# A change to a kernel

A Trainium2 kernel in Tile. Each change is traced through the code before it is run; then its result is given, and at the end why.

## The reference

~~~python
import numpy as np
def setup_inputs():
    batch, m, k, n = 16, 512, 1024, 768
    return {
        "x": np.random.randn(batch, m, k).astype(np.float32),
        "weight": np.random.randn(k, n).astype(np.float32),
        "bias": np.random.randn(n).astype(np.float32),
        "residual": np.random.randn(batch, m, n).astype(np.float32),
    }
def reference(x: np.ndarray, weight: np.ndarray, bias: np.ndarray,
              residual: np.ndarray) -> np.ndarray:
    return (np.matmul(x, weight) + bias + residual).astype(np.float32)
import numpy as _np_drawn
_drawn = setup_inputs
def setup_inputs():
    _np_drawn.random.seed(127224572)
    return _drawn()
~~~

## The kernel

This version passes the check below.

~~~python
from contextlib import ExitStack
import concourse.bass as bass
import concourse.tile as tile
from concourse import mybir
from concourse.bass import ts
from concourse.masks import make_identity
from concourse._compat import with_exitstack
FP32 = mybir.dt.float32
BF16 = mybir.dt.bfloat16
P = 128
QUAD = 32
J = 16
XR = 16
RR = 32
HEAD = 3
XT_N = 4
XB_N = 4
WARM = 12
EARLY_END = 14
TMP_ROW = 16
W_ROW = 14
ADDS = [10, 14, 3, 2, 4, 15, 11, 1, 5, 13, 7, 6, 12, 9, 0, 8]
HEAD_ORDER = [('cast', 0, 'v'), ('cast', 1, 's'), ('tr', 0), ('tr', 1), ('wc', 0, 0, 's'), ('wc', 0, 1, 'g'),
 ('warm', 3), ('mm', 0, 0), ('mm', 1, 0), ('cast', 2, 'sv'), ('cast', 3, 'sv'), ('warm', 3),
 ('tr', 2), ('tr', 3), ('wc', 1, 0, 's'), ('wc', 1, 1, 'v'), ('mm', 2, 0), ('mm', 0, 1),
 ('mm', 1, 1), ('mm', 2, 1), ('wc', 2, 0, 's'), ('wc', 2, 1, 'v'), ('mm', 0, 2), ('mm', 1, 2),
 ('mm', 2, 2), ('wc', 3, 0, 's'), ('wc', 3, 1, 'v'), ('bias',), ('cast', 4, 'sv'), ('mm', 0, 3),
 ('fin', 0), ('mm', 1, 3), ('mm', 2, 3)]
ORDER = [('x', 0, 0, 2), ('w', 0, 0, 2), ('x', 0, 2, 4), ('w', 1, 0, 2), ('b', 0, 0, 0), ('w', 2, 0, 2),
 ('w', 3, 0, 2), ('x', 0, 4, 6), ('x', 0, 6, 10), ('r', 0, 0, 6), ('x', 0, 10, 14),
 ('r', 0, 6, 16), ('x', 0, 14, 16), ('x', 1, 0, 6), ('r', 1, 0, 6), ('x', 1, 6, 16),
 ('r', 1, 6, 16), ('s', 0, 0, 16), ('x', 2, 0, 6), ('r', 2, 0, 6), ('x', 2, 6, 16),
 ('r', 2, 6, 16), ('s', 1, 0, 16), ('x', 3, 0, 6), ('r', 3, 0, 7), ('x', 3, 6, 16),
 ('r', 3, 7, 16), ('s', 2, 0, 16), ('s', 3, 0, 10), ('s', 3, 10, 11, 104), ('s', 3, 11, 13),
 ('s', 3, 13, 14), ('s', 3, 14, 15), ('c', 3, 15, 0), ('c', 3, 15, 1)]
LAST = [(0, 512), (512, 256)]
@with_exitstack
def kernel_body(
    ctx: ExitStack,
    tc: tile.TileContext,
    x: bass.AP,
    weight: bass.AP,
    bias: bass.AP,
    residual: bass.AP,
    out: bass.AP,
):
    nc = tc.nc
    x2d = x.flatten_outer_dims()
    res2d = residual.flatten_outer_dims()
    out2d = out.flatten_outer_dims()
    M, K = x2d.shape
    N = weight.shape[1]
    n_q = K // (2 * P)
    n_t = M // P
    n_s = n_t // J
    chunks = [(0, 512), (512, N - 512)]
    x_d = x2d.rearrange("(S p j) k -> S p j k", p=P, j=J)
    res_d = res2d.rearrange("(S p j) n -> S p j n", p=P, j=J)
    out_d = out2d.rearrange("(S p j) n -> S p j n", p=P, j=J)
    w_d = weight.rearrange("(q p e) n -> p q e n", p=P, e=2)
    sb = ctx.enter_context(tc.tile_pool(name="sb", bufs=1))
    ps = ctx.enter_context(tc.tile_pool(name="ps", bufs=1, space=bass.MemoryType.PSUM))
    def fixed(pool, name, n, shape, dt):
        return [pool.tile(shape, dt, name=f"{name}", tag=f"{name}{i}", bufs=1) for i in range(n)]
    (X,) = fixed(sb, "x_tile", 1, [P, XR, K], FP32)
    (R,) = fixed(sb, "ro", 1, [P, RR, N], FP32)
    XB = fixed(sb, "xb", XB_N, [P, K], BF16)
    XT = fixed(sb, "xt", XT_N, [P, n_q, P, 2], BF16)
    PO = fixed(ps, "psum_o", HEAD, [P, N], FP32)
    PT = fixed(ps, "pt", 2, [P, n_q, P], FP32)
    (w_sb,) = fixed(sb, "w_sb", 1, [P, n_q, 2, N], BF16)
    (bias_sb,) = fixed(sb, "bias_sb", 1, [P, N], FP32)
    (bias_row,) = fixed(sb, "bias_row", 1, [P, N], FP32)
    (ident,) = fixed(sb, "ident", 1, [P, P], FP32)
    (warm,) = fixed(sb, "warm", 1, [P, 512], BF16)
    (warm_a,) = fixed(sb, "warm_a", 1, [1, 2], FP32)
    K_ = tc.keep_in_program_order
    w_st = R[:, W_ROW:W_ROW + 2 * n_q, :]
    done = set()
    queue = list(ORDER)
    def pump():
        while queue:
            kind, S, j0, j1, *cut = queue[0]
            if kind == "c":
                need = [("outc", j1)]
            elif kind in ("w", "b"):
                need = []
            elif kind == "x":
                need = [("cast", t - XR) for t in range(J * S + j0, J * S + j1) if t >= XR]
            elif kind == "r":
                need = [("store", t - RR) for t in range(J * S + j0, J * S + j1) if t >= RR]
                rows = [t % RR for t in range(J * S + j0, J * S + j1)]
                if S < RR // J and any(W_ROW <= r < W_ROW + 2 * n_q for r in rows):
                    need.append(("wcast", n_q - 1))
                if S < RR // J:
                    need += [("add", t) for t in range(EARLY_END) if TMP_ROW + t in rows]
            else:
                need = [("out", J * S + j) for j in range(j0, j1)]
            if not all(n in done for n in need):
                return
            queue.pop(0)
            if kind == "b":
                K_(nc.sync.dma_start(
                    out=bias_row.rearrange("(g p) n -> g p n", p=QUAD)[:, 0, :],
                    in_=bias[None, :].to_broadcast([P // QUAD, N]),
                ))
                continue
            if kind == "w":
                K_(nc.sync.dma_start(out=w_st[:, 2 * S + j0:2 * S + j1, :], in_=w_d[:, S, j0:j1, :]))
                continue
            if kind == "x":
                K_(nc.sync.dma_start(out=X[:, (J * S + j0) % XR:(J * S + j0) % XR + j1 - j0, :], in_=x_d[S, :, j0:j1, :]))
            elif kind == "r":
                K_(nc.sync.dma_start(out=R[:, (J * S + j0) % RR:(J * S + j0) % RR + j1 - j0, :], in_=res_d[S, :, j0:j1, :]))
            else:
                n0, nl = (0, N) if kind == "s" else LAST[j1]
                j1 = j1 if kind == "s" else j0 + 1
                edges = [0, *cut, P]
                for p0, p1 in zip(edges, edges[1:]):
                    K_(nc.sync.dma_start(
                        out=out_d[S, p0:p1, j0:j1, n0:n0 + nl],
                        in_=R[p0:p1, (J * S + j0) % RR:(J * S + j0) % RR + j1 - j0, n0:n0 + nl],
                    ))
                done.update(("store", J * S + j) for j in range(j0, j1))
            done.update((kind, J * S + j) for j in range(j0, j1))
    def mark(*what):
        done.add(what)
        pump()
    def cast(t, how="s"):
        if t < n_t:
            assert ("x", t) in done, t
            src, dst = X[:, t % XR, :], XB[t % XB_N]
            if how == "sv":
                K_(nc.scalar.copy(out=dst[:, 0:K // 2], in_=src[:, 0:K // 2]))
                K_(nc.vector.tensor_copy(out=dst[:, K // 2:K], in_=src[:, K // 2:K]))
            else:
                K_((nc.scalar.copy if how == "s" else nc.vector.tensor_copy)(out=dst, in_=src))
            mark("cast", t)
    def transp(t):
        if t < n_t:
            words = XB[t % XB_N].bitcast(FP32)
            pt = PT[t % 2]
            for q in range(n_q):
                K_(nc.tensor.transpose(out=pt[:, q, :], in_=words[:, ts(q, P)], identity=ident))
            K_(nc.vector.tensor_copy(
                out=XT[t % XT_N].rearrange("p q m e -> p (q m e)"),
                in_=pt.rearrange("p q m -> p (q m)").bitcast(BF16),
            ))
    def mm(t, n0, nl, q, e):
        K_(nc.tensor.matmul(
            PO[t % HEAD][:, n0:n0 + nl], lhsT=XT[t % XT_N][:, q, :, e],
            rhs=w_sb[:, q, e, n0:n0 + nl],
            start=(q == 0 and e == 0), stop=(q == n_q - 1 and e == 1),
        ))
    def row(t, n0=0, nl=N):
        return R[:, t % RR, n0:n0 + nl]
    def tmp(t):
        return R[:, TMP_ROW + t, :]
    adds = list(ADDS) + list(range(max(ADDS) + 1, n_t))
    def pool_adds(upto):
        for t in [t for t in adds if t <= upto]:
            if ("r", t) not in done or (t < EARLY_END and ("fin", t) not in done):
                return
            adds.remove(t)
            r = row(t)
            if t < EARLY_END:
                K_(nc.gpsimd.tensor_add(out=r, in0=r, in1=tmp(t)))
                mark("add", t)
                mark("out", t)
            else:
                K_(nc.gpsimd.tensor_add(out=r, in0=r, in1=bias_sb))
                mark("add", t)
    def finish(t):
        p = PO[t % HEAD]
        if t < EARLY_END:
            K_(nc.vector.tensor_add(out=tmp(t), in0=p, in1=bias_sb))
            mark("fin", t)
        else:
            assert ("add", t) in done, t
            K_(nc.vector.tensor_add(out=row(t), in0=p, in1=row(t)))
            mark("out", t)
    K_(nc.vector.memset(warm, 0.0))
    K_(nc.gpsimd.memset(bias_row, 0.0))
    K_(nc.vector.memset(warm_a, 0.0))
    K_(nc.scalar.copy(out=warm_a, in_=warm_a))
    make_identity(nc, ident)
    for _ in range(WARM):
        K_(nc.tensor.matmul(PO[0][:, 0:512], lhsT=warm[:, 0:P], rhs=warm, start=True, stop=True))
    def bias_rows():
        K_(nc.vector.stream_shuffle(out=bias_sb, in_=bias_row, mask=[0] * QUAD))
    pump()
    for kind, *a in HEAD_ORDER:
        if kind == "bias":
            bias_rows()
        elif kind == "cast":
            cast(*a)
        elif kind == "fin":
            finish(a[0])
        elif kind == "warm":
            for _ in range(a[0]):
                K_(nc.tensor.matmul(PO[HEAD - 1][:, 0:512], lhsT=warm[:, 0:P], rhs=warm, start=True, stop=True))
        elif kind == "tr":
            transp(a[0])
        elif kind == "wc":
            q, e, eng = a
            copy = {"v": nc.vector.tensor_copy, "s": nc.scalar.copy, "g": nc.gpsimd.tensor_copy}[eng]
            K_(copy(out=w_sb[:, q, e, :], in_=w_st[:, 2 * q + e, :]))
            if (q, e) == (n_q - 1, 1):
                mark("wcast", q)
        else:
            for e in range(2):
                for n0, nl in chunks:
                    mm(a[0], n0, nl, a[1], e)
    pump()
    for t in range(HEAD - 1):
        if ("fin", t) not in done:
            finish(t)
        pool_adds(t)
    for t in range(HEAD, n_t):
        cast(t + 2)
        pool_adds(t + 1)
        transp(t + 1)
        if t < n_t - 1:
            for q in range(n_q):
                for e in range(2):
                    for n0, nl in chunks:
                        mm(t, n0, nl, q, e)
        finish(t - 1)
        pool_adds(t + 1)
    t = n_t - 1
    for i, (n0, nl) in enumerate(LAST):
        p = PO[(t - 2 * (i % 2)) % HEAD][:, 512 * (i // 2):512 * (i // 2) + nl]
        for q in range(n_q):
            for e in range(2):
                K_(nc.tensor.matmul(
                    p, lhsT=XT[t % XT_N][:, q, :, e], rhs=w_sb[:, q, e, n0:n0 + nl],
                    start=(q == 0 and e == 0), stop=(q == n_q - 1 and e == 1),
                ))
        K_(nc.vector.tensor_add(out=row(t, n0, nl), in0=p, in1=row(t, n0, nl)))
        mark("outc", i)
    mark("out", t)
    pump()
    assert not queue, queue
_INS = ['x', 'weight', 'bias', 'residual']
_OUTS = [((16, 512, 768), 'float32')]
def kernel(**inputs):
    import numpy as _np
    import concourse.bacc as _bacc
    import concourse.tile as _tile
    from concourse import mybir as _mybir
    from concourse.bass_utils import run_bass_kernel_spmd as _run
    nc = _bacc.Bacc("TRN2", target_bir_lowering=False, num_devices=1)
    arrays, args = {}, []
    for name in _INS:
        a = _np.ascontiguousarray(inputs[name])
        if a.dtype.kind in "iu":
            a = a.astype(_np.int64)
        arrays[f"in_{name}_dram"] = a
        args.append(nc.dram_tensor(f"in_{name}_dram", a.shape, _mybir.dt.from_np(a.dtype), kind="ExternalInput").ap())
    for i, (shape, dtype) in enumerate(_OUTS):
        dt = _mybir.dt.from_np(_np.dtype(dtype))
        args.append(nc.dram_tensor(f"out_{i}_dram", shape, dt, kind="ExternalOutput").ap())
    with _tile.TileContext(nc) as tc:
        kernel_body(tc, *args)
    r = _run(nc, [arrays], core_ids=[0])
    got = tuple(r.results[0][f"out_{i}_dram"] for i in range(len(_OUTS)))
    return got[0]
~~~

## The check

Each version is built for the chip and then run in the instruction-level simulator with its race detector on. The run must end, and the outputs must be finite and agree with the reference within bounds. A version can fail by a data race, a semaphore race, a deadlock, NaN or inf, wrong values, a read of memory that it has not written, or a refusal by the build. The simulator fills memory that was never written with NaN and refuses most reads of bytes that still belong to an earlier tile. Tile gives a tile its slot at its first write; tiles of one tag take their slots in the order in which the code first writes them, while other ready work may be reordered; a deadlock over slots is found when the kernel is built. The race detector takes semaphore waits and drains, with what follows from them, as order. Queue order serves between TensorE's matmuls and transposes, except in the row-tile case below; on another engine it does not order a compute instruction's write after an earlier compute instruction's read, whatever the distance. It also counts as data races, when nothing orders them, two engines on one PSUM bank and 32-partition quadrant, reads included; two matmuls from different row tiles of one tiling mode into one bank and quadrant; and two Pool instructions in which different Q7 cores both read or both write the same 16 partitions, the cores being counted from each operand's start partition. A wait on an engine's compute instruction covers its earlier compute instructions. Most reads of SBUF or PSUM bytes last written under another tensor's name are refused, padding included.

## Change 1, to the kernel above

~~~diff
--- before.py
+++ after.py
@@ -3,7 +3,6 @@
 import concourse.tile as tile
 from concourse import mybir
 from concourse.bass import ts
-from concourse.masks import make_identity
 from concourse._compat import with_exitstack
 FP32 = mybir.dt.float32
 BF16 = mybir.dt.bfloat16
@@ -34,6 +33,66 @@
  ('r', 3, 7, 16), ('s', 2, 0, 16), ('s', 3, 0, 10), ('s', 3, 10, 11, 104), ('s', 3, 11, 13),
  ('s', 3, 13, 14), ('s', 3, 14, 15), ('c', 3, 15, 0), ('c', 3, 15, 1)]
 LAST = [(0, 512), (512, 256)]
+class Program:
+    def __init__(self, tc):
+        nc = tc.nc
+        self.nc, self.tc = nc, tc
+        self.engines = {"pe": nc.tensor, "dve": nc.vector, "act": nc.scalar, "pool": nc.gpsimd, "sp": nc.sync}
+        self.ops, self.writer, self.readers = [], {}, {}
+    def add(self, eng, emit, rd=(), wr=(), dma=False):
+        deps = {self.writer[k] for k in (*rd, *wr) if k in self.writer}
+        for k in wr:
+            deps.update(self.readers.get(k, ()))
+        n = len(self.ops)
+        for k in rd:
+            self.readers.setdefault(k, set()).add(n)
+        for k in wr:
+            self.writer[k], self.readers[k] = n, set()
+        self.ops.append((eng, emit, deps - {n}, dma))
+    def emit(self):
+        ops, known = self.ops, {e: {} for e in self.engines}
+        lane, count, snap, waits = [], {}, [], []
+        for n, (eng, _, deps, dma) in enumerate(ops):
+            mine = (n, 0) if dma else (eng, count.setdefault(eng, 0) + 1)
+            if not dma:
+                count[eng] += 1
+            seen = known[eng]
+            need = {}
+            for d in deps:
+                f, i = lane[d]
+                if (f != eng or eng == "pool") and seen.get(f, -1) < i and i > need.get(f, (-1, 0))[0]:
+                    need[f] = (i, d)
+            need = {
+                f: (i, d) for f, (i, d) in need.items()
+                if not any(snap[d2].get(f, -1) >= i for g, (_, d2) in need.items() if g != f)
+            }
+            for f, (i, d) in need.items():
+                for g, v in (*snap[d].items(), (f, i)):
+                    if seen.get(g, -1) < v:
+                        seen[g] = v
+            waits.append([d for _, d in need.values()])
+            lane.append(mine)
+            own = dict(seen)
+            own[mine[0]] = mine[1]
+            snap.append(own)
+        told = {d for w in waits for d in w}
+        sems = {e: self.tc.alloc_semaphore(f"done_{e}") for e in self.engines if e != "sp"}
+        total, mark = dict.fromkeys(self.engines, 0), {}
+        for n, (eng, emit, _, dma) in enumerate(ops):
+            e = self.engines[eng]
+            for d in waits[n]:
+                e.wait_ge(*mark[d])
+            if emit is None:
+                continue
+            ins = emit(e)
+            if dma:
+                sem = self.tc.alloc_semaphore(f"landed_{n}")
+                mark[n] = (sem, 16)
+                ins.then_inc(sem, 16)
+            elif n in told:
+                total[eng] += 1
+                mark[n] = (sems[eng], total[eng])
+                ins.then_inc(sems[eng], 1)
 @with_exitstack
 def kernel_body(
     ctx: ExitStack,
@@ -52,7 +111,6 @@
     N = weight.shape[1]
     n_q = K // (2 * P)
     n_t = M // P
-    n_s = n_t // J
     chunks = [(0, 512), (512, N - 512)]
     x_d = x2d.rearrange("(S p j) k -> S p j k", p=P, j=J)
     res_d = res2d.rearrange("(S p j) n -> S p j n", p=P, j=J)
@@ -74,10 +132,16 @@
     (ident,) = fixed(sb, "ident", 1, [P, P], FP32)
     (warm,) = fixed(sb, "warm", 1, [P, 512], BF16)
     (warm_a,) = fixed(sb, "warm_a", 1, [1, 2], FP32)
-    K_ = tc.keep_in_program_order
     w_st = R[:, W_ROW:W_ROW + 2 * n_q, :]
+    prog = Program(tc)
+    op = prog.add
+    def rows(a, b, cs=range(len(chunks))):
+        return [("R", r % RR, c) for r in range(a, b) for c in cs]
+    def dma(dst, src, rd, wr):
+        op("sp", lambda e: e.dma_start(out=dst, in_=src), rd, wr, dma=True)
     done = set()
     queue = list(ORDER)
+    stores = []
     def pump():
         while queue:
             kind, S, j0, j1, *cut = queue[0]
@@ -89,69 +153,88 @@
                 need = [("cast", t - XR) for t in range(J * S + j0, J * S + j1) if t >= XR]
             elif kind == "r":
                 need = [("store", t - RR) for t in range(J * S + j0, J * S + j1) if t >= RR]
-                rows = [t % RR for t in range(J * S + j0, J * S + j1)]
-                if S < RR // J and any(W_ROW <= r < W_ROW + 2 * n_q for r in rows):
+                at = [t % RR for t in range(J * S + j0, J * S + j1)]
+                if S < RR // J and any(W_ROW <= r < W_ROW + 2 * n_q for r in at):
                     need.append(("wcast", n_q - 1))
                 if S < RR // J:
-                    need += [("add", t) for t in range(EARLY_END) if TMP_ROW + t in rows]
+                    need += [("add", t) for t in range(EARLY_END) if TMP_ROW + t in at]
             else:
                 need = [("out", J * S + j) for j in range(j0, j1)]
             if not all(n in done for n in need):
                 return
             queue.pop(0)
+            t0, nj = J * S + j0, j1 - j0
             if kind == "b":
-                K_(nc.sync.dma_start(
-                    out=bias_row.rearrange("(g p) n -> g p n", p=QUAD)[:, 0, :],
-                    in_=bias[None, :].to_broadcast([P // QUAD, N]),
-                ))
+                dma(bias_row.rearrange("(g p) n -> g p n", p=QUAD)[:, 0, :],
+                    bias[None, :].to_broadcast([P // QUAD, N]), [], ["bias_row"])
                 continue
             if kind == "w":
-                K_(nc.sync.dma_start(out=w_st[:, 2 * S + j0:2 * S + j1, :], in_=w_d[:, S, j0:j1, :]))
+                dma(w_st[:, 2 * S + j0:2 * S + j1, :], w_d[:, S, j0:j1, :], [],
+                    rows(W_ROW + 2 * S + j0, W_ROW + 2 * S + j1))
                 continue
             if kind == "x":
-                K_(nc.sync.dma_start(out=X[:, (J * S + j0) % XR:(J * S + j0) % XR + j1 - j0, :], in_=x_d[S, :, j0:j1, :]))
+                dma(X[:, t0 % XR:t0 % XR + nj, :], x_d[S, :, j0:j1, :], [],
+                    [("X", t % XR) for t in range(t0, t0 + nj)])
             elif kind == "r":
-                K_(nc.sync.dma_start(out=R[:, (J * S + j0) % RR:(J * S + j0) % RR + j1 - j0, :], in_=res_d[S, :, j0:j1, :]))
+                dma(R[:, t0 % RR:t0 % RR + nj, :], res_d[S, :, j0:j1, :], [], rows(t0, t0 + nj))
             else:
                 n0, nl = (0, N) if kind == "s" else LAST[j1]
+                cs = range(len(chunks)) if kind == "s" else [j1]
                 j1 = j1 if kind == "s" else j0 + 1
                 edges = [0, *cut, P]
                 for p0, p1 in zip(edges, edges[1:]):
-                    K_(nc.sync.dma_start(
-                        out=out_d[S, p0:p1, j0:j1, n0:n0 + nl],
-                        in_=R[p0:p1, (J * S + j0) % RR:(J * S + j0) % RR + j1 - j0, n0:n0 + nl],
-                    ))
+                    dma(out_d[S, p0:p1, j0:j1, n0:n0 + nl],
+                        R[p0:p1, t0 % RR:t0 % RR + j1 - j0, n0:n0 + nl], rows(t0, t0 + j1 - j0, cs), [("out", len(stores))])
+                    stores.append(("out", len(stores)))
                 done.update(("store", J * S + j) for j in range(j0, j1))
             done.update((kind, J * S + j) for j in range(j0, j1))
     def mark(*what):
         done.add(what)
         pump()
+    def copy(eng, dst, src, rd, wr):
+        op(eng, lambda e: (e.copy if eng == "act" else e.tensor_copy)(out=dst, in_=src), rd, wr)
+    def plus(eng, dst, a, b, rd, wr):
+        op(eng, lambda e: e.tensor_add(out=dst, in0=a, in1=b), rd, wr)
+    def fill(eng, dst, v, wr):
+        op(eng, lambda e: e.memset(dst, v), [], [wr])
     def cast(t, how="s"):
         if t < n_t:
             assert ("x", t) in done, t
-            src, dst = X[:, t % XR, :], XB[t % XB_N]
+            src, dst, h = X[:, t % XR, :], XB[t % XB_N], K // 2
+            rd, wr = [("X", t % XR)], [("XB", t % XB_N, i) for i in range(2)]
             if how == "sv":
-                K_(nc.scalar.copy(out=dst[:, 0:K // 2], in_=src[:, 0:K // 2]))
-                K_(nc.vector.tensor_copy(out=dst[:, K // 2:K], in_=src[:, K // 2:K]))
+                copy("act", dst[:, 0:h], src[:, 0:h], rd, wr[:1])
+                copy("dve", dst[:, h:K], src[:, h:K], rd, wr[1:])
             else:
-                K_((nc.scalar.copy if how == "s" else nc.vector.tensor_copy)(out=dst, in_=src))
+                copy("act" if how == "s" else "dve", dst, src, rd, wr)
             mark("cast", t)
     def transp(t):
         if t < n_t:
-            words = XB[t % XB_N].bitcast(FP32)
-            pt = PT[t % 2]
+            words, pt = XB[t % XB_N].bitcast(FP32), PT[t % 2]
             for q in range(n_q):
-                K_(nc.tensor.transpose(out=pt[:, q, :], in_=words[:, ts(q, P)], identity=ident))
-            K_(nc.vector.tensor_copy(
-                out=XT[t % XT_N].rearrange("p q m e -> p (q m e)"),
-                in_=pt.rearrange("p q m -> p (q m)").bitcast(BF16),
+                op("pe", lambda e, q=q: e.transpose(out=pt[:, q, :], in_=words[:, ts(q, P)], identity=ident),
+                   [("XB", t % XB_N, 2 * q // n_q), "ident"], [("PT", t % 2)])
+            copy("dve", XT[t % XT_N].rearrange("p q m e -> p (q m e)"),
+                 pt.rearrange("p q m -> p (q m)").bitcast(BF16), [("PT", t % 2)], [("XT", t % XT_N)])
+    def times(po, lhsT, rhs, first, final, rd, wr):
+        def emit(e):
+            return e.add_instruction(mybir.InstMatmult(
+                name=nc.get_next_instruction_name(),
+                ins=[e.lower_ap(rhs), e.lower_ap(lhsT, for_matmul_weights=True)], outs=[e.lower_ap(po)],
+                start_tensor_calc=first, stop_tensor_calc=final,
+                tile_size=(P, P), tile_position=(0, 0), ldweights=False,
             ))
-    def mm(t, n0, nl, q, e):
-        K_(nc.tensor.matmul(
-            PO[t % HEAD][:, n0:n0 + nl], lhsT=XT[t % XT_N][:, q, :, e],
-            rhs=w_sb[:, q, e, n0:n0 + nl],
-            start=(q == 0 and e == 0), stop=(q == n_q - 1 and e == 1),
-        ))
+        op("pe", emit, rd, wr)
+    def mm(t, q, e, parts, po, wr):
+        lhsT, rd = XT[t % XT_N][:, q, :, e], [("XT", t % XT_N)]
+        op("pe", lambda g: g.ldweights(lhsT), rd)
+        for n0, nl, to in parts:
+            times(po[:, to:to + nl], lhsT, w_sb[:, q, e, n0:n0 + nl], q == 0 and e == 0, q == n_q - 1 and e == 1,
+                  [*rd, ("w", q, e)], [wr])
+    def mm_all(t, qs):
+        for q in qs:
+            for e in range(2):
+                mm(t, q, e, [(n0, nl, n0) for n0, nl in chunks], PO[t % HEAD], ("PO", t % HEAD))
     def row(t, n0=0, nl=N):
         return R[:, t % RR, n0:n0 + nl]
     def tmp(t):
@@ -162,55 +245,57 @@
             if ("r", t) not in done or (t < EARLY_END and ("fin", t) not in done):
                 return
             adds.remove(t)
-            r = row(t)
+            r, rk = row(t), rows(t, t + 1)
             if t < EARLY_END:
-                K_(nc.gpsimd.tensor_add(out=r, in0=r, in1=tmp(t)))
+                plus("pool", r, r, tmp(t), rk + rows(TMP_ROW + t, TMP_ROW + t + 1), rk)
                 mark("add", t)
                 mark("out", t)
             else:
-                K_(nc.gpsimd.tensor_add(out=r, in0=r, in1=bias_sb))
+                plus("pool", r, r, bias_sb, rk + ["bias"], rk)
                 mark("add", t)
     def finish(t):
-        p = PO[t % HEAD]
+        p, pk = PO[t % HEAD], ("PO", t % HEAD)
         if t < EARLY_END:
-            K_(nc.vector.tensor_add(out=tmp(t), in0=p, in1=bias_sb))
+            plus("dve", tmp(t), p, bias_sb, [pk, "bias"], rows(TMP_ROW + t, TMP_ROW + t + 1))
             mark("fin", t)
         else:
             assert ("add", t) in done, t
-            K_(nc.vector.tensor_add(out=row(t), in0=p, in1=row(t)))
+            plus("dve", row(t), p, row(t), [pk] + rows(t, t + 1), rows(t, t + 1))
             mark("out", t)
-    K_(nc.vector.memset(warm, 0.0))
-    K_(nc.gpsimd.memset(bias_row, 0.0))
-    K_(nc.vector.memset(warm_a, 0.0))
-    K_(nc.scalar.copy(out=warm_a, in_=warm_a))
-    make_identity(nc, ident)
-    for _ in range(WARM):
-        K_(nc.tensor.matmul(PO[0][:, 0:512], lhsT=warm[:, 0:P], rhs=warm, start=True, stop=True))
-    def bias_rows():
-        K_(nc.vector.stream_shuffle(out=bias_sb, in_=bias_row, mask=[0] * QUAD))
+    def dummies(n, i):
+        for _ in range(n):
+            op("pe", lambda e: e.matmul(PO[i][:, 0:512], lhsT=warm[:, 0:P], rhs=warm, start=True, stop=True),
+               ["warm"], [("PO", i)])
+    fill("dve", warm, 0.0, "warm")
+    fill("dve", warm_a, 0.0, "warm_a")
+    fill("dve", bias_row, 0.0, "bias_row")
+    copy("act", warm_a, warm_a, ["warm_a"], ["warm_a"])
+    fill("pool", ident, 0.0, "ident")
+    op("pool", lambda e: e.affine_select(
+        out=ident, in_=ident, compare_op=mybir.AluOpType.not_equal, fill=1.0, base=0,
+        pattern=[[-1, P]], channel_multiplier=1,
+    ), ["ident"], ["ident"])
+    dummies(WARM, 0)
     pump()
     for kind, *a in HEAD_ORDER:
         if kind == "bias":
-            bias_rows()
+            op("dve", lambda e: e.stream_shuffle(out=bias_sb, in_=bias_row, mask=[0] * QUAD), ["bias_row"], ["bias"])
         elif kind == "cast":
             cast(*a)
         elif kind == "fin":
             finish(a[0])
         elif kind == "warm":
-            for _ in range(a[0]):
-                K_(nc.tensor.matmul(PO[HEAD - 1][:, 0:512], lhsT=warm[:, 0:P], rhs=warm, start=True, stop=True))
+            dummies(a[0], HEAD - 1)
         elif kind == "tr":
             transp(a[0])
         elif kind == "wc":
             q, e, eng = a
-            copy = {"v": nc.vector.tensor_copy, "s": nc.scalar.copy, "g": nc.gpsimd.tensor_copy}[eng]
-            K_(copy(out=w_sb[:, q, e, :], in_=w_st[:, 2 * q + e, :]))
+            r = W_ROW + 2 * q + e
+            copy({"v": "dve", "s": "act", "g": "pool"}[eng], w_sb[:, q, e, :], w_st[:, 2 * q + e, :], rows(r, r + 1), [("w", q, e)])
             if (q, e) == (n_q - 1, 1):
                 mark("wcast", q)
         else:
-            for e in range(2):
-                for n0, nl in chunks:
-                    mm(a[0], n0, nl, a[1], e)
+            mm_all(a[0], [a[1]])
     pump()
     for t in range(HEAD - 1):
         if ("fin", t) not in done:
@@ -221,26 +306,23 @@
         pool_adds(t + 1)
         transp(t + 1)
         if t < n_t - 1:
-            for q in range(n_q):
-                for e in range(2):
-                    for n0, nl in chunks:
-                        mm(t, n0, nl, q, e)
+            mm_all(t, range(n_q))
         finish(t - 1)
         pool_adds(t + 1)
     t = n_t - 1
     for i, (n0, nl) in enumerate(LAST):
-        p = PO[(t - 2 * (i % 2)) % HEAD][:, 512 * (i // 2):512 * (i // 2) + nl]
+        b = (t - 2 * i) % HEAD
         for q in range(n_q):
             for e in range(2):
-                K_(nc.tensor.matmul(
-                    p, lhsT=XT[t % XT_N][:, q, :, e], rhs=w_sb[:, q, e, n0:n0 + nl],
-                    start=(q == 0 and e == 0), stop=(q == n_q - 1 and e == 1),
-                ))
-        K_(nc.vector.tensor_add(out=row(t, n0, nl), in0=p, in1=row(t, n0, nl)))
+                mm(t, q, e, [(n0, nl, 0)], PO[b], ("PO", b))
+        plus("dve", row(t, n0, nl), PO[b][:, 0:nl], row(t, n0, nl), [("PO", b)] + rows(t, t + 1, [i]), rows(t, t + 1, [i]))
         mark("outc", i)
     mark("out", t)
     pump()
     assert not queue, queue
+    op("sp", None, stores)
+    with tc.tile_critical():
+        prog.emit()
 _INS = ['x', 'weight', 'bias', 'residual']
 _OUTS = [((16, 512, 768), 'float32')]
 def kernel(**inputs):
~~~

### Trace

**Step 1. The hunks, in order.**
- Import of `make_identity` dropped.
- `Program`: records ops with read and write keys, derives waits, and allocates `done_pe/dve/act/pool` plus one `landed_n` per DMA.
- `n_s` removed.
- `K_` replaced by `op`, `rows`, `dma`, `stores`. Keys are `("R", row, chunk)`.
- `pump`: same DMAs with keys on `X`, `R`, `bias_row`, `out`.
- `cast`, `transp`: keys `("XB", slot, half)`, `("PT", i)`, `("XT", slot)`.
- `times`, `mm`, `mm_all`: one `ldweights` followed by matmuls with `ldweights=False` into `PO`.
- `pool_adds`, `finish`: keys on `R` rows, `"bias"`, `PO`.
- Prologue: the `bias_row` memset moves from Pool to DVE; `ident` is built inline.
- Tail: `b = (t - 2*i) % HEAD`, a final SP wait on `stores`, and everything emitted inside `tc.tile_critical()`.

**Step 2. Which waits does `emit` produce?** All `then_inc` and `wait_ge` calls in the body now come from `Program`. The filter is `(f != eng or eng == "pool")`. A DMA's lane is its integer `n`, so it never equals `"sp"` and DMA dependencies are kept. Pool waits on itself. Dependencies PE→PE, ACT→ACT and DVE→DVE are dropped. PE→PE is served by queue order, with every new matmul at `tile_position=(0, 0)` and size 128×128. Each ACT→ACT and DVE→DVE pair needs a chain through another engine; steps 7 to 9 test those.

**Step 3. Semaphores.** `ORDER` has 35 entries, and the cut at 104 makes one of them two DMAs: 36 `landed_n`, each incremented by 16 once and awaited at 16. With the four `done_*` that is 40, against 256 on the core. Each `done_*` has one incrementing engine, and `mark[n]` is its running total, so only op `n` can meet that value. Every dependency has an index below its waiter, so no cycle can form. How Tile treats a critical section of this size is not printed.

**Step 4. Identity and prologue.** Pool memsets `ident` to 0, then `affine_select` waits on `done_pool` because `eng == "pool"`. With `channel_multiplier=1` and `pattern=[[-1, P]]` the value is p − j. It is kept where nonzero and filled with 1.0 on the diagonal, assuming fill applies where the comparison fails; the builder's text is not printed. The transposes read `"ident"` and wait. `warm` and `warm_a` go DVE→PE and DVE→ACT with waits. The `b` DMA writes `"bias_row"` and waits for the DVE memset; the shuffle waits for that DMA, which brings the memset along.

**Step 5. Split weight load.** For t=0, q=0, e=0: `ldweights(XT[0][:,0,:,0])`, bf16, then matmuls into `PO[0][:,0:512]` and `PO[0][:,512:768]`, each with `first=True`. `PO` is 3072 bytes, so two banks, and each chunk sits in its own bank. Does anything replace the weights between the load and its matmuls? `mm` records the three ops consecutively, and dummies and transposes fall only between calls of `mm`. `XT` readers include the matmuls, so the DVE copy refilling `XT[0]` at t=4 waits for the last matmul of tile 0. Whether the hand-built `InstMatmult` fields are accepted is not visible here.

**Step 6. PSUM and key geometry.** 3×2 + 2×1 = 8 banks, unchanged. Keys cover whole PSUM tiles and only DVE reads PSUM. `transp(2)` waits for the DVE copy out of `PT[0]`; `mm_all(3)` waits for `finish(0)` on `PO[0]`. Transpose q reads bf16 columns 256q..256q+255, and `2*q//4` gives halves 0,0,1,1, which matches. In the tail t=63: i=0 gives b=0, last read by `finish(60)`; i=1 gives 61%3=1, last read by `finish(61)`; both are keyed. Store `('c',3,15,0)` reads columns 0:512 under chunk key 0 while DVE writes 512:768 under key 1, which is disjoint.

**Step 7. ACT against itself.** ACT writes `XB` and `w_sb`. `cast(5)` rewrites `XB[1]`, written by `cast(1)`; it waits for the transposes of tile 1, which waited for `cast(1)`. `w_sb` slices are written once. The chain through PE holds on every trip.

**Step 8. DVE writes after DVE accesses.** `w_st` is rows 14..21 and `tmp(t)` is row 16+t. DVE reads rows 17, 19, 21 in `wc (1,1)`, `(2,1)`, `(3,1)`; `finish(1)`, `finish(3)`, `finish(5)` overwrite them on DVE. `finish(1)` waits for the last matmul of tile 1, and PE had already waited at `('mm',0,3)` for `("w",3,1)`, the latest of those three copies. That wait covers the earlier ones, so all three are ordered. `finish(46)` on row 14 follows `finish(14)` through store, reload and Pool add. The DVE half of `cast(4)` on `XB[0]` waits for transpose q=3 of tile 0. None of these is open.

**Step 9. DVE reads after a DVE write.** Writer: `stream_shuffle(out=bias_sb, ...)`, key `"bias"`. Reader: `plus("dve", tmp(t), p, bias_sb, [pk, "bias"], ...)`. The DVE stream at the end of the head is `wc (3,1)`, shuffle, half of `cast(4)`, `finish(0)`. The `"bias"` dependency has `f == eng == "dve"` and is filtered out. Does another chain carry it? `finish(0)` depends on `("PO",0)`, whose writer is the last matmul of `('mm',0,3)`, and on row 16, read by ACT in `wc (1,0)`. That matmul's latest DVE wait is `("w",3,1)`, which precedes the shuffle; `XT[0]` was copied earlier still. The ACT copy waited only for a DMA. So no wait of `finish(0)` follows from the shuffle. `finish(1)` and `finish(2)` depend on `('mm',1,3)` and `('mm',2,3)`, which know no later DVE op either. `finish(3)` is the first covered one, since `mm_all(3)` waits for `finish(0)`. The Pool add for t=14 reads `"bias"` across engines and is ordered.

The Trainium skill, "VectorE: DVE Perf Modes", states that the pipeline flush does not make a same-engine read-after-write safe; it also records that one intervening DVE op removed the stale read in its measurement, and the half of `cast(4)` does intervene here. The detector, however, counts waits and drains as order and grants queue order to TensorE. The write of `bias_sb` and its read in `finish(0)` have neither a wait nor a drain between them.

**Step 10. Remaining DMAs.** `('r',0,6,16)` writes rows 14 and 15 and waits for their ACT and Pool readers. `('x',1,0,6)` waits for casts 0..5. The final SP op waits for all stores, each with its own `("out", k)` key.

**Step 11. Forecast.** Cross-engine keys, banks, semaphore counts and tail indices hold. The one open pair is the DVE shuffle writing `bias_sb` and `finish(0)` reading it; it is missing from the wait graph on every schedule and is met at the end of the head. A refusal of the hand-built matmul would come earlier but has no printed line behind it. A pass would need the detector to accept DVE queue order for a read two instructions after the write. The expected first failure is a data race on `bias_sb`.

Verdict before the run: it fails with a data race (chance of passing: 30 in 100).

### Result

The version failed with a data race.

~~~text
RaceCondition: Single-core race (core 0)
READ(bias_sb_77) without proper synchronization with prior op WRITE(bias_sb_77) which is DVE instruction #14, but this READ is only synchronized with DVE instructions through #13.
Prior Instruction I-250 : DVE StreamShuffle wait:S[landed_22]>=16 out=[dt.float32@bias_sb_77_set:[[768, 128], [1, 768]]] in=[dt.float32@bias_row_78_set:[[768, 128], [1, 768]]] mask=(0, 0, 0, 0, 0, 0, 0, 0, 0, 0, 0, 0, 0, 0, 0, 0, 0, 0, 0, 0, 0, 0, 0, 0, 0, 0, 0, 0, 0, 0, 0, 0) 
Current Instruction I-265 : DVE TensorTensor wait:S[done_pe]>=6 out=[dt.float32@ro_62_set+12288:[[24576, 128], [1, 768]]] in=[dt.float32@psum_o_71_set:[[768, 128], [1, 768]], dt.float32@bias_sb_77_set:[[768, 128], [1, 768]]] op=AluOpType.add  update:S[done_dve]++1
~~~

## Trying a fix

Step 9 found this fault: DVE instruction #14 is the shuffle writing `bias_sb`; the race is its read in `finish(0)`, whose `done_pe` wait reaches DVE only through #13. The filter must keep own-engine dependencies on DVE and ACT, which also covers `finish(1)` and `finish(2)`.

~~~diff
--- before.py
+++ after.py
@@ -61,5 +61,5 @@
             for d in deps:
                 f, i = lane[d]
-                if (f != eng or eng == "pool") and seen.get(f, -1) < i and i > need.get(f, (-1, 0))[0]:
+                if (f != eng or eng != "pe") and seen.get(f, -1) < i and i > need.get(f, (-1, 0))[0]:
                     need[f] = (i, d)
             need = {
~~~

The filter now drops only PE's own dependencies, so `finish(0)` waits on `done_dve` for the shuffle, unless another wait implies it. Each own-engine wait names an earlier operation, so it closes no cycle, and no semaphore is added. The remaining risk is a later fault the race hid, such as wrong values from the split weight load or a wrongly pruned wait. The keys recount cleanly, so a pass is likely. Chance of passing: 84 in 100.

The patched version passed the check.

The pass confirms the forecast; it was not run on a chip. The patch cures the fault: `finish(0)` now waits for the shuffle, giving up only DVE's freedom to rely on queue order there. "`finish(1)` and `finish(2)`": `finish(2)` was already ordered through `transp(4)`. "must keep" for ACT is false: step 7's PE chain covers it, so `eng in ("pool", "dve")` would also do, though untested.

## Why change 1 failed

The message gives the rule: a read must be synchronised with the earlier write, same engine included. In the original kernel Tile's generated semaphores ordered this pair; inside `tc.tile_critical()` the waits come from `Program`. Harm on a chip is not settled (not run): the page that step 9 names measured no stale read once one DVE op stood in between, as the DVE half of `cast(4)` does here, but a measurement is no guarantee.

The trace in hindsight. The forecast was right. Step 9 decided it, by following the waits of `finish(0)` back to PE's latest DVE wait. One claim of step 9 is false: `finish(3)` is not the first covered reader. At t=3 `transp(4)` precedes `finish(2)`: its transposes wait for the DVE half of `cast(4)`, issued after the shuffle, and its DVE copy out of `PT[0]` waits for them. So `finish(2)` is already ordered, and only `finish(0)` and `finish(1)` were open. Step 11's "one open pair" leaves out `finish(1)`, which step 9 had named. Steps 3, 4 and 5 flagged unprinted builder behaviour: the size of the critical section, the fill of `affine_select`, the hand-built `InstMatmult`. The run reached the simulator, so the build accepted them, and the patched version differs only in one line of `Program`, so in the simulator the identity and the split weight load give right values. The doubt in step 11 is settled: DVE queue order did not cover the read, even with an op in between.

To carry over. When a change replaces Tile's semaphores with a hand-written dependency tracker that skips same-engine edges, list each pair of accesses to the same bytes on one engine of which at least one is a write, and check that a semaphore wait or a drain, direct or through another engine, orders the later after the earlier. Between compute instructions, only on TensorE does queue order serve instead, except between two matmuls from different row tiles of one tiling mode into one bank and quadrant.
